# A change to a kernel

A Trainium2 kernel in Tile. Each change is traced through the code before it is run; then its result is given, and at the end why.

## The inputs

From the reference program:

~~~python
D_MODEL = 2048
BATCH = 1
SEQ = 512
DEPTH = 1
CHUNK = 64
Q_BLOCK = 128
EPS = 1e-6
CONV_WIDTH = 1024
CONV_K = 3
MLA_HEADS = 16
Q_LORA = 512
KV_LORA = 512
QK_NOPE = 128
QK_ROPE = 64
V_HEAD = 128
MLA_WIDTH = MLA_HEADS * V_HEAD
ROPE_THETA = 10000.0
MEM_TOKENS = 256
MEM_HEADS = 4
MEM_HEAD_DIM = 256
MEM_WIDTH = MEM_HEADS * MEM_HEAD_DIM
IN_SPLITS = (
    CONV_WIDTH, CONV_WIDTH, CONV_WIDTH, CONV_WIDTH,
    Q_LORA, KV_LORA, QK_ROPE, MLA_WIDTH,
    MEM_WIDTH, MEM_WIDTH,
    D_MODEL, D_MODEL, D_MODEL,
)
IN_WIDTH = sum(IN_SPLITS)
kernel_name = "hybrid_conv_mla_memory_block"
_drawn_inputs = setup_inputs
def setup_inputs(seed: int = 0) -> dict:
    key = jax.random.key(seed)
    ks = jax.random.split(key, 24)
    f32 = jnp.float32
    def w(k, shape, fan_in):
        return jax.random.normal(k, shape, f32) * (fan_in ** -0.5)
    def gain(k, shape):
        return 1.0 + 0.02 * jax.random.normal(k, shape, f32)
    x = jax.random.normal(ks[0], (BATCH, SEQ, D_MODEL), f32)
    offsets = jax.random.randint(ks[1], (BATCH, 1), 0, 64, dtype=jnp.int32) * CHUNK
    positions = (offsets + jnp.arange(SEQ, dtype=jnp.int32)[None, :]).astype(jnp.int32)
    mem = jax.random.normal(ks[2], (BATCH, MEM_TOKENS, D_MODEL), f32)
    L = DEPTH
    return {
        "x": x,
        "positions": positions,
        "mem": mem,
        "norm_g": gain(ks[3], (L, D_MODEL)),
        "w_in": w(ks[4], (L, D_MODEL, IN_WIDTH), D_MODEL),
        "conv_w": w(ks[5], (L, CONV_K, CONV_WIDTH), CONV_K),
        "w_conv_out": w(ks[6], (L, CONV_WIDTH, D_MODEL), CONV_WIDTH),
        "mla_q_norm_g": gain(ks[7], (L, Q_LORA)),
        "w_uq": w(ks[8], (L, Q_LORA, MLA_HEADS * (QK_NOPE + QK_ROPE)), Q_LORA),
        "mla_kv_norm_g": gain(ks[9], (L, KV_LORA)),
        "w_ukv": w(ks[10], (L, KV_LORA, MLA_HEADS * (QK_NOPE + V_HEAD)), KV_LORA),
        "mla_qn_nope_g": gain(ks[11], (L, QK_NOPE)),
        "mla_qn_rope_g": gain(ks[12], (L, QK_ROPE)),
        "mla_kn_nope_g": gain(ks[13], (L, QK_NOPE)),
        "mla_kn_rope_g": gain(ks[14], (L, QK_ROPE)),
        "w_mla_out": w(ks[15], (L, MLA_WIDTH, D_MODEL), MLA_WIDTH),
        "mem_norm_g": gain(ks[16], (L, D_MODEL)),
        "w_mem_kv": w(ks[17], (L, D_MODEL, 2 * MEM_WIDTH), D_MODEL),
        "mem_qn_g": gain(ks[18], (L, MEM_HEAD_DIM)),
        "mem_kn_g": gain(ks[19], (L, MEM_HEAD_DIM)),
        "w_mem_out": w(ks[20], (L, MEM_WIDTH, D_MODEL), MEM_WIDTH),
        "w_o": w(ks[21], (L, D_MODEL, D_MODEL), D_MODEL),
    }
def setup_inputs(seed=0):
    import zlib
    import numpy as np
    out = dict(_drawn_inputs(seed))
    spreads = {}
    factors = {'norm_g': 4.709,
     'mla_q_norm_g': 42.467,
     'mla_kv_norm_g': 50.678,
     'mla_qn_nope_g': 48.624,
     'mla_qn_rope_g': 64.0,
     'mla_kn_nope_g': 49.142,
     'mla_kn_rope_g': 64.0,
     'mem_norm_g': 43.198,
     'mem_qn_g': 44.11,
     'mem_kn_g': 46.175}
    for name, (base, spread) in spreads.items():
        noise = np.random.default_rng([zlib.crc32(name.encode()), seed]).standard_normal(out[name].shape)
        drawn = base * np.exp(spread * noise) if base else spread * noise
        out[name] = __import__('jax').numpy.asarray(drawn.astype(out[name].dtype))
    for name, factor in factors.items():
        out[name] = (out[name] * factor).astype(out[name].dtype)
    return out
~~~

## The kernel

This version passes the check below. Parts that the changes do not touch are left out, as marked.

~~~python
from contextlib import ExitStack
import numpy as np
import concourse.bacc as bacc
import concourse.bass as bass
import concourse.tile as tile
from concourse import mybir
from concourse.bass_utils import run_bass_kernel_spmd
F32 = mybir.dt.float32
F32R = mybir.dt.float32r
I32 = mybir.dt.int32
AF = mybir.ActivationFunctionType
ALU = mybir.AluOpType
AX = mybir.AxisListType
P = 128
S = 512
D = 2048
KB = D // P
NTB = S // P
HS = S // 2
M = 256
EPS = 1e-6
HEADS = 16
NG = HEADS // 2
MLA_SCALE = float(np.float32(192) ** np.float32(-0.5))
MEM_SCALE = 1.0 / 16.0
NEG = -1e30
MAGIC = 12582912.0
KC = 2
# ... lines 29 to 36 stand in the diff
def parts_of(value, bits, n):
    out = []
    for _ in range(n):
        if value == 0.0:
            out.append(0.0)
            continue
        e = int(np.floor(np.log2(value)))
        q = 2.0 ** (e - bits + 1)
        part = np.floor(value / q) * q
        out.append(float(part))
# ... lines 47 to 50 left out
class Lines:
    def __init__(self, pool, small, name):
        self.pool, self.small, self.name = pool, small, name
    def tile(self, shape, dtype, name, tag=None, **kw):
        n = 4 * int(np.prod(shape[1:]))
        if n < LINE:
            return self.small.tile(shape, dtype, name=name, tag=tag or f"{self.name}_{name}",
                                   bufs=4 if tag else 1)
        if n % LINE:
            assert len(shape) == 2
# ... lines 61 to 68 stand in the diff
        es = ExitStack()
        p = es.enter_context(tc.tile_pool(name=name, bufs=bufs, side=side, reuse_waits="tile"))
        return Lines(p, small, name), es.close
    const = Lines(ctx.enter_context(tc.tile_pool(name="const", bufs=1)), small, "const")
    small.tile([P, SMALL_FILL], F32, name="fill")
    top = ctx.enter_context(tc.tile_pool(name="top", bufs=1, side="right"))
    top.tile([P, TOP_FILL], F32, name="topfill")
    dram = ctx.enter_context(tc.tile_pool(name="dram", bufs=1, space=bass.MemoryType.DRAM))
    psum = ctx.enter_context(tc.tile_pool(name="ps", bufs=4, space=bass.MemoryType.PSUM))
    ctx.enter_context(tc.manual_schedule(engines={mybir.EngineType.SP}))
    def bank(tag):
        return psum.tile([P, 512], F32, tag=tag, name=tag)
    def split(src, hi, lo, g=None):
        act.activation(hi, src, AF.Copy, scale=1.0 if g is None else g)
        if g is None:
            vec.tensor_tensor(out=lo, in0=src, in1=r32(hi), op=ALU.subtract)
        else:
            vec.scalar_tensor_tensor(out=lo, in0=src, scalar=g, in1=r32(hi),
                                     op0=ALU.mult, op1=ALU.subtract)
# ... lines 88 to 91 left out
    def rstd_of(ss, n, scale, p, eps=EPS, out=None):
        t = p.tile([P, 8], F32, tag="rs_t", name="rs_t", bufs=2)[:, :n]
        r = p.tile([P, 8], F32, tag="rs_r", name="rs_r", bufs=4)[:, :n] if out is None else out
        vec.tensor_scalar(out=t, in0=ss, scalar1=scale, scalar2=eps, op0=ALU.mult, op1=ALU.add)
        pool.tensor_tensor(out=r, in0=t, in1=mhalf[:, :n], op=ALU.pow)
        return r
    def transpose4(src, tag="aux"):
        b = bank(tag)
        for i, s in enumerate(src):
            nc.tensor.transpose(out=b[:, i * P:(i + 1) * P], in_=s, identity=ident)
        return b
# ... lines 103 to 114 stand in the diff
    qe = const.tile([P, NTB], F32, name="qe")
    kr2 = [const.tile([P, 2], F32, name=f"kr{i}") for i in range(NTB)]
    ke = [const.tile([P, 1], F32, name=f"ke{i}") for i in range(NTB)]
    def g(col):
        return gains[:, col:col + 1]
    def dramt(shape, name):
        return dram.tile(shape, F32, name=name)
    ckvdram = dramt([NTB, P, 512], "ckvdram")
# ... lines 123 to 131 left out
    ring, close_ring = open_pool("ring", "left")
    for tag, n in (("wf", NF), ("w", NW)):
        ring.tile([P, 2, 512], F32, tag=tag, name=tag, bufs=n)
# ... lines 135 to 137 left out
    def open_work(order):
        nonlocal work, close_work
        work, close_work = open_pool("work", "left")
        for tag in order:
            work.tile([P, 2, 512], F32, tag=tag, name=tag, bufs=NQ if tag == "q" else NB1)
    def q(name, dtype=F32):
        return work.tile([P, 2, 512], dtype, tag="q", name=name, bufs=NQ)
# ... lines 145 to 148 left out
    def w(name, dtype=F32):
        wlive[0] += 1
        assert wlive[0] <= NW
        return ring.tile([P, 2, 512], dtype, tag="w", name=name, bufs=NW)
    def w_done(n=1):
        wlive[0] -= n
    def flat(t):
        return t.rearrange("p k n -> p (k n)")
# ... lines 157 to 159 left out
    def forms_of(src, n=1024, cut=False):
        tag, nb = "wf", NF
        if deep[0] is not None:
            deep[0] += 1
            if deep[0] % 5 > 2:
                tag, nb = "w", NW
        hi = ring.tile([P, 2, 512], F32R, tag=tag, name="whi", bufs=nb)
        lo = ring.tile([P, 2, 512], F32R, tag=tag, name="wlo", bufs=nb)
        step = n // 2 if cut else n
        for c in range(0, n, step):
            cols = slice(c, c + step)
            split(flat(src)[:, cols], flat(hi)[:, cols], flat(lo)[:, cols])
        return hi, lo
    loads, place, raws, issued = [], {}, {}, [0]
    AHEAD = 8
    cap, limit = [NW], [None]
    def fetch(key):
        k = place[key]
        while issued[0] < len(loads) and (issued[0] <= k or (issued[0] < min(k + AHEAD, limit[0])
                                                             and wlive[0] < cap[0])):
            kk, src = loads[issued[0]]
# ... lines 181 to 184 left out
    def done(key):
# ... lines 186 to 190 left out
    class Step:
        def __init__(self, forms, parts, after=()):
            self.forms, self.parts, self.after = forms, parts, list(after)
# ... lines 194 to 205 left out
        for _ in gen:
# ... lines 207 to 216 left out
    def f_group(src, B, results, tag):
# ... lines 218 to 223 left out
        def forms(name, c):
            w00, w01, w11, w10 = ((gid, k, c) for k in ("00", "01", "11", "10"))
            if name in ("P1", "P2", "P4"):
                key = {"P1": w00, "P2": w10, "P4": w11}[name]
# ... lines 228 to 245 left out
        def products(ws, name, c):
            slot = SLOT[name]
            first = slot not in bk
            if first:
                bk[slot] = bank(tag)
            hi, lo = (flat(t).rearrange("p (k n) -> p k n", k=4) for t in ws)
# ... lines 252 to 261 left out
    def t_group(src, B, results, lead=False):
# ... lines 263 to 275 left out
        for key, ws in ((("11b", w11),) if lead else (("11", w11), ("00b", w00))) + (("10", w10),):
            for c in range(4):
                to_load((gid, key, c), ws[c])
        def forms(name, c):
            key, other, op, dead = {
# ... lines 281 to 294 left out
        def products(ws, name, c):
            slot = SLOT[name]
            first = slot not in bk
            if first:
                bk[slot] = [bank("acc" if slot in "XW" else "aux") for _ in range(2)]
            hi, lo = ws
# ... lines 301 to 310 left out
    def d_group(src, acts, tag, results, mode="T", nb=4, order=None):
        gid = count[0] = count[0] + 1
        banks, order = [], list(order or range(src.shape[0]))
# ... lines 314 to 319 left out
        def products(ws, c, k):
            if not banks:
                banks.extend(bank(tag) for _ in range(nb))
            hi, lo = ws
            for i in range(nb):
                cols = slice(i * P, (i + 1) * P)
                x = acts[KC * c + k]
                st, sp = c == order[0] and k == 0, c == order[-1] and k == KC - 1
                if mode == "T":
                    mm3(banks[i], (x[0][:, cols], x[1][:, cols]), (hi[:, k], lo[:, k]), st, sp)
                else:
                    mm3(banks[i], (hi[:, k, cols], lo[:, k, cols]), x, st, sp)
        for c in order:
            steps.append(Step(lambda c=c: forms(c),
                              [lambda ws, c=c, k=k: products(ws, c, k) for k in range(KC)],
                              [lambda: results(banks)] if c == order[-1] else []))
    def after(i, f, front=False):
        steps[i].after.insert(0 if front else len(steps[i].after), f)
    def tokens_of(b0, b1, f):
        return {"00": tuple(t[..., :HS] for t in b0), "T1": tuple(t[..., HS:] for t in b0),
                "10": tuple(t[..., :HS] for t in b1), "11": tuple(t[..., HS:] for t in b1),
                "T3": f[0], "T2": f[1], "T4": f[2]}
    def halves(t):
        return t[:, :, :HS], t[:, :, HS:]
    def build_sums(E, O):
        t, t2 = q("t"), q("t2")
        e0, e1 = halves(E)
        o0, o1 = halves(O)
        v = [a_.rearrange("p (k n) -> p k n", k=2) for a_ in (t[:, 0], t[:, 1], t2[:, 0])]
        vec.tensor_tensor(out=v[0], in0=o1, in1=e1, op=ALU.subtract)
        vec.tensor_tensor(out=v[1], in0=v[0], in1=e0, op=ALU.add)
        vec.tensor_tensor(out=v[2], in0=o0, in1=v[1], op=ALU.subtract)
        vec.tensor_tensor(out=e1, in0=e1, in1=e0, op=ALU.subtract)
        fs = []
        for s in (t[:, 0], t[:, 1], t2[:, 0]):
            f = q("f", F32R)
            split(s, f[:, 0], f[:, 1])
            fs.append(f)
        return fs
    def build(B, c, E, O, new_b0, fs=None):
        fs = fs or build_sums(E, O)
        x0 = [new_b0("b0", F32R) for _ in range(2)]
        split(flat(E), flat(x0[0]), flat(x0[1]))
        x1 = [b1() for _ in range(2)]
        split(flat(O), flat(x1[0]), flat(x1[1]))
        for k in range(2):
# ... lines 366 to 384 stand in the diff
        if c:
            vec.tensor_tensor(out=flat(xacc[0]), in0=flat(xacc[0]), in1=flat(sq), op=ALU.add)
        else:
# ... lines 388 to 409 stand in the diff
                c == 0 and k == 0, c == 7 and k == KC - 1)
    crow = []
    krow_ = []
    def kv_results(n):
        if n == 0:
            crow.extend(q("crow") for _ in range(2))
            krow_.append(q("kraw")[:, 0, :NTB * 64].rearrange("p (a b) -> p a b", a=NTB))
        for i, b in enumerate(banks_kv[n]):
            t = crow[i // 2][:, i % 2]
            if n == 0:
                act.activation(t[:, :NK], b[:, :NK], AF.Copy)
            else:
                vec.tensor_copy(t[:, NK:], b[:, :512 - NK])
                act.activation(krow_[0][:, i], b[:, 512 - NK:NK], AF.Copy)
        if n:
# ... lines 425 to 432 stand in the diff
    def make_scale():
        b = bank("aux")
        for i in range(NTB):
            for kk in range(KC):
                nc.tensor.matmul(b[:, i:i + 1], lhsT=xacc[0][:, kk, i * P:(i + 1) * P], rhs=one,
                                 start=kk == 0, stop=kk == KC - 1)
        v = const.tile([P, NTB], F32, name="xv")
        vec.tensor_scalar(out=v, in0=b[:, :NTB], scalar1=1.0 / D, scalar2=EPS, op0=ALU.mult, op1=ALU.add)
        r = const.tile([P, NTB], F32, name="xr")
        pool.tensor_tensor(out=r, in0=v, in1=mhalf[:, :NTB], op=ALU.pow)
        vec.tensor_scalar(out=xe, in0=v, scalar1=EPS, scalar2=None, op0=ALU.mult)
# ... lines 444 to 446 left out
        scale.append(q("scale")[:, 0])
        act.activation(scale[0], b, AF.Copy)
    BX = [None] * 8
    fx = {}
    def normalize(c):
        for j in (c, c + 4):
            for k in range(KC):
                t = xraw[j][:, k]
                vec.scalar_tensor_tensor(out=t, in0=t, scalar=g(G_NORM + KC * j + k), in1=scale[0],
                                         op0=ALU.mult, op1=ALU.mult)
    def sums_x(c):
        fx[c] = build_sums(xraw[c], xraw[c + 4])
    def q_results(banks):
        for i in range(2):
            t = q("cq")
            for j in range(2):
                act.activation(t[:, j], banks[2 * i + j], AF.Copy)
# ... lines 464 to 474 stand in the diff
        if c:
            after(first + 2 * c - 2, lambda c=c: sums_x(c))
    def pair(t):
        return t.rearrange("p (b t) -> p b t", b=2)
    def f_results(consume):
        sc = {}
        def results(name, bk):
            if name == "P1":
                sc["uv"] = q("uv")
            u, v = sc["uv"][:, 0], sc["uv"][:, 1]
            if name == "P1":
                act.activation(u, bk["X"], AF.Copy)
            elif name == "P7":
                act.activation(v, bk["Y"], AF.Copy)
            elif name == "P5":
                vec.tensor_tensor(out=v, in0=bk["Z"], in1=v, op=ALU.add)
            elif name == "P6":
                vec.tensor_tensor(out=u, in0=bk["W"], in1=u, op=ALU.add)
                r1 = q("r1")
                vec.tensor_tensor(out=r1[:, :, :HS], in0=pair(bk["Y"]), in1=pair(u), op=ALU.add)
                vec.tensor_tensor(out=r1[:, :, HS:], in0=pair(u), in1=pair(v), op=ALU.add)
                consume(1, r1)
            elif name == "P3":
                sc["r0"] = q("r0")
                vec.tensor_tensor(out=sc["r0"][:, :, HS:], in0=pair(bk["Z"]), in1=pair(u), op=ALU.add)
            elif name == "P2":
                act.activation(sc["r0"][:, :, :HS], pair(bk["X"]), AF.Copy)
                consume(0, sc["r0"])
        return results
    def z_group(d, n0):
        def consume(half, r):
            act.activation(flat(r), flat(r), AF.Silu)
            nc.scalar.dma_start(two(d, n0 + 2 * half), r)
        return f_results(consume)
    def t_results(put, direct, early=None, add=None, own=True):
        sc, seen = {}, set()
        def results(name, bk):
            seen.add(name)
            if name in ("P1", "P7"):
                k, slot = ("u", "X") if name == "P1" else ("v", "Y")
                sc[k] = q(k)
                for tt in range(2):
                    act.activation(sc[k][:, tt], bk[slot][tt], AF.Copy)
                if early and name == "P7":
# ... lines 519 to 553 left out
    def block_of(grp):
        def at(d, t, n):
            c0 = 1024 * grp + 512 * n
            return d[2 * t:2 * t + 2, :, c0:c0 + 512].rearrange("t p f -> p t f")
        return at
    def rows_group(d, grp, func):
        at = block_of(grp)
        def put(t, n, r):
            if func is not AF.Copy:
                act.activation(flat(r), flat(r), func)
            nc.scalar.dma_start(at(d, t, n), r)
# ... lines 565 to 572 left out
    keep = {}
    def conv_rows(h, second):
        def put(t, n, r):
            if n:
                if second:
                    act.activation(flat(r), flat(r), AF.Silu)
                keep[second, t] = r
            else:
                k = keep[second, t]
                vec.tensor_tensor(out=flat(k), in0=flat(r), in1=flat(k), op=ALU.mult)
# ... lines 583 to 586 left out
        return t_results(put, direct, own=False)
# ... lines 588 to 600 left out
        vec.scalar_tensor_tensor(out=cv, in0=cu[:, 1:S + 1], scalar=g(wc + 1), in1=cv, op0=ALU.mult, op1=ALU.add)
        vec.scalar_tensor_tensor(out=cv, in0=cu[:, 2:S + 2], scalar=g(wc + 2), in1=cv, op0=ALU.mult, op1=ALU.add)
        vec.tensor_tensor(out=cv, in0=bz, in1=cv, op=ALU.mult)
# ... lines 604 to 648 left out
        vec.tensor_scalar(out=v, in0=b[:, :2], scalar1=1.0 / D, scalar2=EPS, op0=ALU.mult, op1=ALU.add)
        pool.tensor_tensor(out=mr, in0=v, in1=mhalf[:, :2], op=ALU.pow)
        vec.tensor_scalar(out=me, in0=v, scalar1=EPS, scalar2=None, op0=ALU.mult)
# ... lines 652 to 662 left out
    def mem_results(grp):
        def keys(banks):
# ... lines 665 to 676 left out
            for f2 in range(2):
# ... lines 678 to 683 left out
                for ff in range(2):
                    f = 2 * f2 + ff
                    hi = P2["kv"].tile([P, M], F32R, name=f"mkh{grp}{f}")
                    lo = P2["kv"].tile([P, M], F32R, name=f"mkl{grp}{f}")
                    split(b[:, ff * M:(ff + 1) * M], hi, lo, g(G_MK + ff))
                    mkT[4 * grp + f] = (hi, lo)
        def values(banks):
            for i, b in enumerate(banks):
                hi = P2["kv"].tile([P, 512], F32R, name=f"mvh{grp}{i}")
                lo = P2["kv"].tile([P, 512], F32R, name=f"mvl{grp}{i}")
                split(b, hi, lo, mr[:, i:i + 1])
                mv[i][grp - 2] = (hi, lo)
# ... lines 696 to 701 left out
    def mem_attend(head):
# ... lines 703 to 711 left out
        vec.tensor_tensor(out=rows, in0=rows, in1=r.unsqueeze(2).to_broadcast([P, NTB, M]), op=ALU.mult)
# ... lines 713 to 720 left out
        for i2 in range(2):
# ... lines 722 to 733 left out
            for ii in range(2):
                act.activation(p[:, ii], sb[:, ii * M:(ii + 1) * M], AF.Exp, scale=MEM_SCALE,
                               bias=nm[:, ii:ii + 1], accum_out=sm[:, ii:ii + 1])
# ... lines 737 to 742 left out
        for j in range(2):
            b = transpose4([t[:, j * P:(j + 1) * P] for t in pr])
            t = pq.tile([P, 2, S], F32R, tag=f"ph{j}", name=f"ph{j}", bufs=2)
            split(b, t[:, 0], t[:, 1])
            pts.append((t[:, 0], t[:, 1]))
# ... lines 748 to 750 left out
        for f in range(2):
            yb = bank("aux")
            c0 = (head % 2) * M + f * P
            for j in range(2):
                v = mv[j][head // 2]
                mm3(yb, (v[0][:, c0:c0 + P], v[1][:, c0:c0 + P]), pts[j], j == 0, j == 1)
# ... lines 757 to 759 left out
    def go(h):
        return lambda: next(heads_m[h], None)
    for s, h in ((0, 0), (1, 0), (2, 1), (8, 0), (9, 1), (11, 0), (12, 1), (14, 1), (16, 0), (17, 2), (18, 3),
                 (19, 2), (24, 2), (25, 3), (27, 2), (28, 3)):
        after(first_m + s, go(h))
    HALF = 32
    lat = {}
# ... lines 767 to 773 stand in the diff
        rgain = pcr.tile([P, 2, 64], F32, name="rgain")
        nc.gpsimd.dma_start(rgain, a["rgain"])
        lat["mask"] = pc.tile([P, S], F32, name="mask")
        nc.gpsimd.dma_start(lat["mask"], a["mask"])
        lat["invd"] = pc.tile([P, 4], F32, name="invd")
        vec.memset(lat["invd"][:, 0:2], 1.0 / 128)
        vec.memset(lat["invd"][:, 2:4], 1.0 / 64)
        lat["zero"] = pc.tile([P, P], F32, name="zero")
        vec.memset(lat["zero"], 0.0)
        pos_f = pcr.tile([P, NTB], F32, name="pos_f")
        vec.tensor_copy(pos_f, pos_i)
        ang = pcr.tile([P, NTB, HALF], F32, name="ang")
        for i in range(NTB):
            vec.tensor_scalar(out=ang[:, i, :], in0=invf, scalar1=pos_f[:, i:i + 1], scalar2=None, op0=ALU.mult)
        T0 = 2.0 * np.pi
# ... lines 789 to 791 left out
        mcount = pcr.tile([P, NTB, HALF], F32, name="mcount")
        kcount = pcr.tile([P, NTB, HALF], F32, name="kcount")
        rough = pcr.tile([P, NTB, HALF], F32, name="rough")
# ... lines 795 to 802 left out
        less(rough, ang, mcount, float(np.float32(sum(mp[3:]))))
# ... lines 804 to 812 left out
        vec.tensor_scalar(out=ang, in0=ang, scalar1=3.1415925, scalar2=-3.1415925, op0=ALU.min, op1=ALU.max)
        sn = pcr.tile([P, NTB, HALF], F32, name="sn")
        cs = pcr.tile([P, NTB, HALF], F32, name="cs")
        act.activation(sn, ang, AF.Sin)
        act.activation(cs, ang, AF.Sin, scale=0.5)
        vec.tensor_tensor(out=cs, in0=cs, in1=cs, op=ALU.mult)
        vec.tensor_scalar(out=cs, in0=cs, scalar1=-2.0, scalar2=1.0, op0=ALU.mult, op1=ALU.add)
        for n, (nm, p) in enumerate((("q", pc), ("k", pcr))):
            ct = p.tile([P, NTB, 64], F32, name="cos" + nm)
            st = p.tile([P, NTB, 64], F32, name="sin" + nm)
# ... lines 823 to 836 left out
        eng.tensor_tensor(out=ta, in0=src, in1=ct, op=ALU.mult)
        eng.tensor_tensor(out=tb[..., lo_], in0=src[..., hi_], in1=st[..., lo_], op=ALU.mult)
        eng.tensor_tensor(out=tb[..., hi_], in0=src[..., lo_], in1=st[..., hi_], op=ALU.mult)
# ... lines 840 to 858 left out
    def key_rotary():
# ... lines 860 to 869 left out
        lat["kr"] = (pc.tile([P, S], F32R, name="krh"), pc.tile([P, S], F32R, name="krl"))
        split(b, *lat["kr"])
    def query_scale():
        p = P2["memq"]
        acc = [p.tile([P, 2, 512], F32, tag="rows", name="cqsq", bufs=2) for _ in range(2)]
        for i in range(2):
            act.activation(flat(acc[i]), flat(lat["q"][i]), AF.Square)
        vec.tensor_tensor(out=flat(acc[0]), in0=flat(acc[0]), in1=flat(acc[1]), op=ALU.add)
# ... lines 878 to 882 left out
        vec.scalar_tensor_tensor(out=qe, in0=b[:, :NTB], scalar=1.0 / 512, in1=xe, op0=ALU.mult, op1=ALU.add)
        vec.tensor_scalar(out=qe, in0=qe, scalar1=EPS, scalar2=None, op0=ALU.mult)
# ... lines 885 to 903 left out
    def chunk_forms(src, n):
        raw = w("raw")
# ... lines 906 to 923 left out
    def dense_steps(banks, src, n, xT, fine=False):
        nch = len(xT) // KC
        for c in range(nch):
            ws = ready_forms.pop() if ready_forms else chunk_forms(src[c], n)
            hi, lo = (flat(t)[:, :KC * n].rearrange("p (k n) -> p k n", k=KC) for t in ws)
            order = [(i, k) for i in range(NTB) for k in range(KC)]
# ... lines 930 to 939 left out
    def keys_values(grp, res, vbank):
# ... lines 941 to 945 left out
        for i, b in enumerate(banks):
# ... lines 947 to 955 left out
            split(bv[:, :, P:], vh, vl, kr2[i][:, 0:1])
            vs.append((vh, vl))
            for h in range(2):
                act.activation(kn[:, i, h], bv[:, h, :P], AF.Copy, scale=r[:, h:h + 1])
        yield
    def queries(grp, res):
# ... lines 962 to 967 left out
        banks = [bank("acc") for _ in range(NTB)]
        yield from dense_steps(banks, a["w_uq"][grp], 384, cqT, grp > 0)
        for i, b in enumerate(banks):
# ... lines 971 to 983 left out
        rotate(vec, qt, qa, qb, cosq.unsqueeze(2).to_broadcast([P, NTB, 2, 64]),
               sinq.unsqueeze(2).to_broadcast([P, NTB, 2, 64]))
        vec.tensor_tensor(out=qd, in0=qa, in1=qb, op=ALU.add)
    def project(grp, res, vbank):
        yield from keys_values(grp, res, vbank)
        yield from queries(grp, res)
    def run(*gens):
        for it in gens:
# ... lines 992 to 997 stand in the diff
    pt3 = []
    for i in range(2):
        pair_ = (pa.tile([P, 256], F32R, name=f"pt3{i}h"), pa.tile([P, 256], F32R, name=f"pt3{i}l"))
        for t in pair_:
            act.activation(t[:, :P], zero, AF.Copy)
        pt3.append(pair_)
    def attend(head, h, qrb, res):
        kn, vs, qn, qd = res["k"], res["v"], res["qn"], res["qd"]
        z = pa.tile([P, S], F32, tag="z", name="z", bufs=3)
        nc.gpsimd.dma_start(z, zdram[head])
        def feat(src, tag, gcol):
            b = transpose4(src)
            hi = pa.tile([P, S], F32R, tag=tag + "h", name=tag + "h", bufs=2)
            lo = pa.tile([P, S], F32R, tag=tag + "l", name=tag + "l", bufs=2)
            split(b, hi, lo, g(gcol))
            return hi, lo
        kT = feat([kn[:, i, h] for i in range(NTB)], "kT", G_KN)
        qT = feat([qn[:, i, h] for i in range(NTB)], "qT", G_QN)
        if h == 0:
            b = transpose4([qd[:, i].rearrange("p a b -> p (a b)") for i in range(NTB)])
            for own, other in ((slice(0, 64), slice(64, P)), (slice(64, P), slice(0, 64))):
                t = pa.tile([P, S], F32R, tag="qr", name="qr", bufs=2)
                act.activation(t[own], b[own], AF.Copy)
                vec.tensor_tensor(out=t[other], in0=b[own], in1=r32(t[own]), op=ALU.subtract)
                qrb.append(t)
        qr = qrb[h]
        yield
        ps = []
        for i in range(NTB):
# ... lines 1027 to 1029 left out
            sb = bank("aux")
# ... lines 1031 to 1037 left out
            vec.tensor_tensor_reduce(out=s, in0=sb[:, :wd], in1=mask[:, S - wd:], op0=ALU.add, op1=ALU.min,
                                     scale=-MLA_SCALE, scalar=3e38, accum_out=mx)
            sm = pa.tile([P, 1], F32, tag="sm", name="sm", bufs=4)
            act.activation(s, s, AF.Exp, scale=-1.0, bias=mx, accum_out=sm)
# ... lines 1042 to 1047 left out
        for j in range(NTB):
# ... lines 1049 to 1052 left out
            if j < 3:
                hi = pa.tile([P, S - q0], F32R, tag=f"pth{j}", name=f"pth{j}", bufs=2)
                lo = pa.tile([P, S - q0], F32R, tag=f"ptl{j}", name=f"ptl{j}", bufs=2)
                split(b[:, q0:], hi, lo)
            else:
                hi, lo = pt3[head % 2]
# ... lines 1059 to 1063 left out
        for j, (q0, hi, lo) in enumerate(pts):
            mm3(yb[:, q0:], (vs[j][0][:, h], vs[j][1][:, h]), (hi, lo), j == 0, j == NTB - 1)
        vec.tensor_tensor(out=z, in0=yb, in1=z, op=ALU.mult)
# ... lines 1067 to 1082 left out
    def act_cut(n0, c, acts, raw, new, free=None):
        hi, lo = new("acth", F32R), new("actl", F32R)
        split(flat(raw), flat(hi), flat(lo))
        acts.extend((hi[:, k], lo[:, k]) for k in range(2))
    def act_hooks(n0, first):
        acts, raw = [], {}
# ... lines 1089 to 1096 left out
    def gated(grp, b, results, more=None):
        tiles = {}
        def at(d, t):
            return d[2 * t:2 * t + 2, :, 512 * grp:512 * (grp + 1)].rearrange("t p f -> p t f")
# ... lines 1101 to 1132 left out
    def mla_group(grp):
        at = block_of(grp)
        gate = {}
        def early(t, n):
            gate[t, n] = q("g")
            nc.gpsimd.dma_start(gate[t, n], at(gdram[2], t, n))
        def store(t, n, r):
            nc.gpsimd.dma_start(at(mdram, t, n), r, accum_op=ALU.add)
        def put(t, n, r):
            vec.tensor_tensor(out=flat(r), in0=flat(r), in1=flat(gate[t, n]), op=ALU.mult)
            store(t, n, r)
        def direct(x, r):
            for tt in range(2):
                vec.tensor_tensor(out=r[:, tt], in0=x[tt], in1=gate[0, 0][:, tt], op=ALU.mult)
            store(0, 0, r)
        return t_results(put, direct, early)
    for grp in range(2):
        t_group(a["w_mla_out"][grp], BA, mla_group(grp), lead=grp == 0)
    BO, ready = [None] * 8, {}
    def conv_results(grp, t, at, tiles):
        m = tiles["m", t]
        vec.tensor_tensor(out=flat(m), in0=flat(m), in1=flat(tiles["g", t]), op=ALU.add)
        ready[grp, t] = m
    def turn(grp):
        E, O = q("E"), q("O")
        for f in range(4):
            b = transpose4([ready[grp, i // 2][:, i % 2, f * P:(f + 1) * P] for i in range(4)],
                           "aux" if grp % 2 else "acc")
            act.activation((O if f % 2 else E)[:, f // 2], b, AF.Copy)
        build(BO, grp, E, O, blk)
    first_c = len(steps)
    acts_c = act_hooks(8, first_c)
    for grp in range(4):
        load, multiply = gated(grp, 1, conv_results, mdram)
        d_group(a["w_conv_out"][grp], acts_c, "aux" if grp % 2 else "acc", multiply)
        after(first_c + 4 * grp + 1, load)
    after(first_c + 15, free_acts, True)
    def out_group(grp):
        at = block_of(grp)
        xs = {}
        def early(t, n):
            xs[t, n] = q("x")
            nc.gpsimd.dma_start(xs[t, n], at(a["x"], t, n))
        def put(t, n, r):
            nc.scalar.dma_start(at(out, t, n), r)
# ... lines 1178 to 1184 stand in the diff
    for grp in range(4):
        after(first_c + 4 * grp + (4 if grp < 3 else 5), lambda grp=grp: turn(grp))
    deep[0] = None
    limit[0] = len(loads)
    cap[0] = NW - 4
    for c in range(4):
        raw = w("araw")
        nc.sync.dma_start(raw, two(adram, 2 * c))
        act_cut(0, c, acts, raw, blk if c < 2 else w)
        w_done()
# ... lines 1195 to 1200 stand in the diff
    open_work(("b1", "q"))
    run_all(late_steps)
    close_work()
    close_h()
    close_ring()
def chunks(w, cols):
    w = np.concatenate([w[:, c0:c0 + n] for c0, n in cols], axis=1) if len(cols) > 1 else \
        w[:, cols[0][0]:cols[0][0] + cols[0][1]]
    k, n = w.shape
    return np.ascontiguousarray(
        w.reshape(k // (P * KC), KC, P, n).transpose(0, 2, 1, 3)).reshape(k // (P * KC), P, KC * n)
def groups(w, c0, total, n=512):
    return np.stack([chunks(w, [(c0 + i * n, n)]) for i in range(total // n)])
def two_by_two(w, cols, near=False):
    w = np.concatenate([w[:, c0:c0 + n] for c0, n in cols], axis=1)
    if near:
        w = w.reshape(8, 2, P, 512).transpose(1, 0, 2, 3)
    w = w.reshape(2, 2, 4, P, 2, HS)
    w = np.stack([w[k, :, :, :, n] for k, n in ((0, 0), (0, 1), (1, 1), (1, 0))])
    return np.ascontiguousarray(w.transpose(0, 1, 3, 2, 4)).reshape(8, P, 4 * HS)
def two_by_two_t(w, near=False):
# ... lines 1222 to 1224 left out
    w = np.stack([w[k, :, :, :, n] for k, n in ((0, 0), (0, 1), (1, 1), (1, 0))])
    return np.ascontiguousarray(w.transpose(0, 1, 3, 2, 4)).reshape(16, P, KC * 512)
def per_partition(v):
    return np.asarray(v).reshape(-1, P).T
def layout(inp):
    i = {k: np.asarray(v) for k, v in inp.items()}
    w_in = i["w_in"][0]
    a = {}
    a["memT"] = np.ascontiguousarray(i["mem"][0].reshape(M, KB, P).transpose(2, 1, 0))
    a["xT"] = np.ascontiguousarray(i["x"][0].reshape(S, KB, P).transpose(2, 1, 0))
    a["pos"] = np.ascontiguousarray(i["positions"][0].reshape(NTB, P).T)
    cw = i["conv_w"][0].reshape(3, 8, P).transpose(2, 1, 0).reshape(P, 24)
    a["gains"] = np.ascontiguousarray(np.concatenate(
# ... lines 1238 to 1240 left out
    a["rgain"] = np.ascontiguousarray(np.broadcast_to(
        np.stack([i["mla_qn_rope_g"][0], i["mla_kn_rope_g"][0]])[None], (P, 2, 64)))
    a["ident"] = np.eye(P, dtype=np.float32)
# ... lines 1244 to 1268 left out
def kernel(**inputs):
    arrays = layout(inputs)
    nc = bacc.Bacc("TRN2", target_bir_lowering=False, num_devices=1)
    aps = {k: nc.dram_tensor(f"in_{k}", v.shape, mybir.dt.from_np(v.dtype), kind="ExternalInput").ap()
# ... lines 1273 to 1278 left out
~~~

## The check

Each version is built for the chip and then run in the instruction-level simulator with its race detector on. The run must end, and the outputs must be finite and agree with the reference within bounds. A version can fail by a data race, a semaphore race, a deadlock, NaN or inf, wrong values, a read of memory that it has not written, or a refusal by the build. The simulator fills memory that was never written with NaN and refuses most reads of bytes that still belong to an earlier tile. Tile gives a tile its slot at its first write; tiles of one tag take their slots in the order in which the code first writes them, while other ready work may be reordered; a deadlock over slots is found when the kernel is built.

## Change 1, to the kernel above

~~~diff
--- before.py
+++ after.py
@@ -29,8 +29,9 @@
 ORDER_FIRST = "ppppp0p0p0p1p1p0p1"
 ORDER = "pp0Lppp01pp01pp01p"
 ORDER_LAST = "0p0p1pLp0p1p0p1p1"
+WARM = 5
 LINE = 512
-SMALL_FILL = 56
+SMALL_FILL = 64
 TOP_FILL = 120
 G_NORM, G_MEM, G_Q, G_KV, G_QN, G_KN, G_MQ, G_MK, G_CONV, G_END = (
     0, 16, 32, 36, 40, 41, 42, 44, 46, 70)
@@ -61,8 +62,152 @@
             full = [shape[0], -(-n // LINE) * LINE // 4]
             return self.pool.tile(full, dtype, name=name, tag=tag or name, **kw)[:, :shape[1]]
         return self.pool.tile(shape, dtype, name=name, tag=tag or name, **kw)
+class Op:
+    __slots__ = ("eng", "occ", "lat", "call", "preds", "succs", "tiles", "left", "at", "prio", "gets", "idx", "dep", "kind")
+class Player:
+    QUEUES = {"tensor": "PE", "vector": "DVE", "scalar": "ACT", "gpsimd": "POOL", "sync": "SP"}
+    def __init__(self, nc):
+        self.nc, self.ops = nc, None
+        for n in self.QUEUES:
+            setattr(self, n, Queue(self, getattr(nc, n), self.QUEUES[n]))
+    def start(self):
+        self.ops, self.access, self.first, self.kept = [], {}, {}, set()
+    def add(self, eng, call, kind, writes, reads):
+        op = Op()
+        op.eng, op.call, op.idx, op.kind = eng, call, len(self.ops), kind
+        op.occ, op.lat = cost(eng, kind, writes, reads)
+        op.preds, op.succs, op.gets, op.tiles = set(), [], [], []
+        for ap, store in [(a, False) for a in reads] + [(a, True) for a in writes]:
+            t = ap.tensor
+            lo = ap.offset
+            hi = lo + sum(s * (n - 1) for s, n in list(ap.ap)[1:]) + 1
+            if t.name.startswith("out"):
+                continue
+            for o, l, h, st in self.access.setdefault(t.name, []):
+                if (store or st) and l < hi and lo < h and o is not op:
+                    op.preds.add(o)
+            self.access[t.name].append((op, lo, hi, store))
+            if getattr(t, "cap_key", None) is not None and ap.space != bass.MemoryType.DRAM:
+                if t.name not in self.first:
+                    self.first[t.name] = (op, str(t.cap_key), t.tag_meta.bufs)
+                    op.gets.append(t.name)
+                if t.name not in op.tiles:
+                    op.tiles.append(t.name)
+        for o in op.preds:
+            o.succs.append(op)
+        self.ops.append(op)
+    def order(self, kept):
+        ops = self.ops
+        for op in reversed(ops):
+            op.prio = op.occ + max((s.prio for s in op.succs), default=0.0)
+        use, queue, free = {}, {}, {}
+        for op in ops:
+            for t in op.tiles:
+                use[t] = use.get(t, 0) + 1
+        for t, (op, key, bufs) in self.first.items():
+            queue.setdefault(key, [])
+            free.setdefault(key, [0.0] * bufs)
+            if self.access[t][0][3]:
+                queue[key].append(t)
+            else:
+                op.gets.remove(t)
+                free[key].pop()
+        for op in ops:
+            op.left, op.dep = len(op.preds), 0.0
+        clock = dict.fromkeys(self.QUEUES.values(), 0.0)
+        ready = {e: [] for e in clock}
+        for op in ops:
+            if not op.left:
+                ready[op.eng].append(op)
+        out, last = [], {}
+        low = 0
+        done = [False] * len(ops)
+        while len(out) < len(ops):
+            while low < len(ops) and done[low]:
+                low += 1
+            best = None
+            for e, c in ready.items():
+                for op in c:
+                    if op.idx > low + REACH:
+                        continue
+                    at = max(clock[e], op.dep)
+                    need = {}
+                    for t in op.gets:
+                        key = self.first[t][1]
+                        n = need.get(key, 0)
+                        if queue[key][n] != t or len(free[key]) <= n:
+                            at = None
+                            break
+                        at = max(at, sorted(free[key])[n])
+                        need[key] = n + 1
+                    if at is None:
+                        continue
+                    rank = (max(at, clock[e] + SLACK), self.rank(op))
+                    if best is None or rank < best[0]:
+                        best = rank, op, at
+            _, op, at = best
+            op.at = at
+            for t in op.gets:
+                key = self.first[t][1]
+                queue[key].pop(0)
+                free[key].remove(min(free[key]))
+            clock[op.eng] = at + op.occ
+            for t in op.tiles:
+                last[t] = max(last.get(t, 0.0), at + op.lat + SEM)
+                use[t] -= 1
+                if not use[t] and not kept(t):
+                    free[self.first[t][1]].append(last[t])
+            ready[op.eng].remove(op)
+            done[op.idx] = True
+            far = op.kind == "dma_start"
+            for s in op.succs:
+                s.dep = max(s.dep, at + (op.lat + SEM if far or s.eng != op.eng else op.occ))
+                s.left -= 1
+                if not s.left:
+                    ready[s.eng].append(s)
+            out.append(op)
+        return sorted(out, key=lambda o: o.at)
+    def rank(self, op):
+        return op.idx
+    def play(self, tc, kept=lambda t: False):
+        out = self.order(kept)
+        self.ops = None
+        E = mybir.EngineType
+        with tc.manual_schedule(engines={E.PE, E.DVE, E.Activation, E.Pool, E.SP}):
+            for op in out:
+                op.call()
+        return out
+class Queue:
+    def __init__(self, player, real, eng):
+        self.player, self.real, self.eng = player, real, eng
+    def __getattr__(self, kind):
+        f = getattr(self.real, kind)
+        def call(*args, **kw):
+            if self.player.ops is None:
+                return f(*args, **kw)
+            aps = [(k, v) for k, v in list(enumerate(args)) + list(kw.items()) if hasattr(v, "tensor")]
+            writes = [v for k, v in aps if k in (0, "out", "accum_out")]
+            reads = [v for k, v in aps if k not in (0, "out", "accum_out")]
+            self.player.add(self.eng, lambda: f(*args, **kw), kind, writes, reads)
+        return call
+SEM, SLACK, REACH = 0.05, 0.0, 10 ** 6
+def cost(eng, kind, writes, reads):
+    n = max(int(np.prod(a.shape[1:])) for a in (writes[:1] if kind != "tensor_reduce" else reads))
+    if kind == "dma_start":
+        return {"SP": (0.45, 3.0), "ACT": (0.37, 2.5), "POOL": (0.6, 3.0)}[eng]
+    if eng == "PE":
+        occ = 0.109 if kind == "transpose" else max(n, 136) / 2250
+        return occ, occ + 0.163
+    if eng == "ACT":
+        occ = 0.0009 * n + (0.045 if reads[0].space != bass.MemoryType.PSUM else 0.02)
+        occ += 0.09 * (len(reads) > 1) + 0.1 * (len(writes) > 1)
+        return occ, occ + 0.1
+    if eng == "POOL":
+        return 0.33 + 0.165 * n, 0.35 + 0.165 * n
+    occ = n / 960 + 0.067 + 0.06 * (kind == "scalar_tensor_tensor")
+    return occ, occ + 0.085
 def body(ctx, tc, a, out):
-    nc = tc.nc
+    nc = Player(tc.nc)
     act, vec, pool = nc.scalar, nc.vector, nc.gpsimd
     small = ctx.enter_context(tc.tile_pool(name="small", bufs=1))
     def open_pool(name, side="left", bufs=1):
@@ -103,12 +248,10 @@
     gains = const.tile([P, G_END], F32, name="gains")
     nc.scalar.dma_start(gains, a["gains"])
     ident = const.tile([P, P], F32, name="ident")
-    nc.scalar.dma_start(ident, a["ident"])
     mhalf = const.tile([P, 8], F32, name="mhalf")
     vec.memset(mhalf, -0.5)
     one = const.tile([P, 1], F32, name="one")
     vec.memset(one, 1.0)
-    act.activation(one, one, AF.Copy)
     xe = const.tile([P, NTB], F32, name="xe")
     mr = const.tile([P, 2], F32, name="mr")
     me = const.tile([P, 2], F32, name="me")
@@ -366,19 +509,25 @@
             B[2 * c + k] = tokens_of([t[:, k] for t in x0], [t[:, k] for t in x1],
                                      [(f[:, 0, k * HS:(k + 1) * HS], f[:, 1, k * HS:(k + 1) * HS]) for f in fs])
     open_work(("q", "b1"))
+    early = ExitStack()
+    early.enter_context(tc.manual_schedule(engines={mybir.EngineType.Activation}))
+    warm, wb = q("warm")[:, 0], bank("acc")
+    vec.memset(warm[:, :HS], 0.0)
+    for _ in range(WARM):
+        nc.tensor.matmul(wb[:, :HS], lhsT=warm[:, :P], rhs=warm[:, :HS], start=True, stop=True)
     xraw, hx = [None] * 8, [None] * KB
     xacc = []
-    def x_chunk(c):
+    def x_load(c):
         t = xraw[c] = q("xraw")
         hi, lo = (blk("xhi"), blk("xlo")) if c < 4 else (b1("xhi"), b1("xlo"))
-        if c == 0:
-            for k in range(KC):
+        for k in range(KC):
+            hx[KC * c + k] = (hi[:, k], lo[:, k])
+            if c == 0:
                 nc.sync.dma_start(t[:, k], a["xT"][:, k])
-        else:
+        if c:
             nc.sync.dma_start(t, a["xT"][:, KC * c:KC * (c + 1)])
-        for k in range(KC):
-            split(t[:, k], hi[:, k], lo[:, k], g(G_NORM + KC * c + k))
-            hx[KC * c + k] = (hi[:, k], lo[:, k])
+    def x_split(c, k):
+        split(xraw[c][:, k], *hx[KC * c + k], g(G_NORM + KC * c + k))
     def x_squares(c):
         sq = q("sq")
         act.activation(flat(sq), flat(xraw[c]), AF.Square)
@@ -388,22 +537,36 @@
             xacc.append(sq)
     NK = 288
     banks_kv = {}
+    def first_forms():
+        raw, src = w("raw"), a["w_ckv0"][0]
+        for c0 in (0, NK):
+            nc.scalar.dma_start(flat(raw)[:, c0:c0 + NK], src[:, c0:c0 + NK])
+        nc.scalar.dma_start(ident, a["ident"])
+        act.activation(one, one, AF.Copy)
+        x_load(0)
+        x_split(0, 0)
+        r = forms_of(raw, NK)
+        x_split(0, 1)
+        split(*(flat(t)[:, NK:2 * NK] for t in (raw, *r)))
+        w_done()
+        return r
     def kv_forms(n, c):
+        if n + c == 0:
+            return first_forms()
         if n == 0:
-            x_chunk(c)
+            x_load(c)
+            for k in range(KC):
+                x_split(c, k)
         raw = w("raw")
-        src = a[f"w_ckv{n}"][c]
-        for c0 in range(0, 2 * NK, NK if c == 0 else 2 * NK):
-            c1 = c0 + (NK if c == 0 else 2 * NK)
-            nc.sync.dma_start(flat(raw)[:, c0:c1], src[:, c0:c1])
-        r = forms_of(raw, 2 * NK, c == 0)
+        nc.sync.dma_start(flat(raw)[:, :2 * NK], a[f"w_ckv{n}"][c])
+        r = forms_of(raw, 2 * NK)
         w_done()
         return r
     def kv_products(ws, n, c):
         if c == 0:
             banks_kv[n] = [bank("acc" if n else "aux") for _ in range(NTB)]
         hi, lo = (flat(t)[:, :2 * NK].rearrange("p (k n) -> p k n", k=2) for t in ws)
-        for i, k in ([(i, k) for k in range(KC) for i in range(NTB)] if c == 0 else
+        for i, k in ([(i, k) for k in range(KC) for i in range(NTB)] if n + c == 0 else
                      [(i, k) for i in range(NTB) for k in range(KC)]):
             x, cols = hx[KC * c + k], slice(i * P, (i + 1) * P)
             mm3(banks_kv[n][i][:, :NK], (x[0][:, cols], x[1][:, cols]), (hi[:, k], lo[:, k]),
@@ -425,8 +588,7 @@
             for i in range(2):
                 nc.scalar.dma_start(two(ckvdram, 2 * i), crow[i])
             nc.scalar.dma_start(krdram, krow_[0])
-    for n in range(2):
-        for c in range(8):
+    for n, c in [(n, c) for c in range(2) for n in range(2)] + [(n, c) for n in range(2) for c in range(2, 8)]:
             steps.append(Step(lambda n=n, c=c: kv_forms(n, c), [lambda ws, n=n, c=c: kv_products(ws, n, c)],
                               [lambda n=n: kv_results(n)] if c == 7 else []))
     scale = []
@@ -464,11 +626,12 @@
             nc.scalar.dma_start(two(cqdram, 2 * i), t)
     first = len(steps)
     for c in range(8):
-        after(c, lambda c=c: x_squares(c))
-    after(7, make_scale)
+        after(c + 2, lambda c=c: x_squares(c))
+    after(5, early.close)
+    after(9, make_scale)
     for c in range(4):
-        after(9 + c, lambda c=c: normalize(c))
-    after(13, lambda: sums_x(0))
+        after(10 + c, lambda c=c: normalize(c))
+    after(14, lambda: sums_x(0))
     d_group(a["w_cq"], hx, "aux", q_results, "F", order=(0, 4, 1, 5, 2, 6, 3, 7))
     for c in range(4):
         after(first + 2 * c + 1, lambda c=c: build(BX, c, xraw[c], xraw[c + 4], blk, fx[c]), True)
@@ -767,7 +930,7 @@
     def rotary_tables():
         pc, pcr = P2["lat"], P2["latrow"]
         tabs = {}
-        pos_i = pcr.tile([P, NTB], I32, name="pos_i")
+        pos_i = pcr.tile([P, P], I32, name="pos_i")[:, :NTB]
         nc.gpsimd.dma_start(pos_i, a["pos"])
         invf = pcr.tile([P, HALF], F32, name="invf")
         nc.gpsimd.dma_start(invf, a["invf"])
@@ -992,6 +1155,7 @@
             if it is not None:
                 next(it, None)
     deep[0] = 0
+    nc.start()
     res0 = {}
     run_all(queries(0, res0))
     run_all(keys_values(0, res0, "aux"))
@@ -1178,7 +1342,7 @@
         def direct(x, r):
             for tt in range(2):
                 vec.tensor_tensor(out=r[:, tt], in0=x[tt], in1=xs[0, 0][:, tt], op=ALU.add)
-            put(0, 0, r)
+                nc.scalar.dma_start(at(out, 0, 0)[:, tt], r[:, tt])
         return t_results(put, direct, early, lambda t, n: xs[t, n])
     for grp in range(2):
         t_group(a["w_o"][grp], BO, out_group(grp), lead=grp == 0)
@@ -1195,6 +1359,13 @@
     late_steps = run_range(first_o, len(steps))
     a0, a1 = prev
     run(*[{"p": late_steps, "L": late, "0": a0, "1": a1}[c] for c in ORDER_LAST])
+    ends = {}
+    for t, (op, key, bufs) in nc.first.items():
+        ends.setdefault(t.rsplit("_", 1)[0], []).append(t)
+    keep = {t.tensor.name for t in raws.values()}
+    for n, c in (("whi", 1), ("wlo", 1), ("acc", 4), ("acth", 99), ("actl", 99)):
+        keep.update(ends[n][-c:])
+    nc.play(tc, keep.__contains__)
     close_p()
     close_a()
     P2["close_lat"]()
~~~

### Trace

1. Hunks in order.
   - Constants: `WARM = 5`; `SMALL_FILL` 56 to 64.
   - New `Op`, `Player`, `Queue`, `cost`: record instructions after `nc.start()`, order them in Python, emit them in `play`.
   - `nc = Player(tc.nc)`: every `act`, `vec`, `pool` call goes through `Queue`.
   - The `ident` load and the `one` activation leave the constants block.
   - Warm matmuls on a "q" tile and an "acc" bank; ACT in manual order; `x_chunk` becomes `x_load` and `x_split`.
   - `first_forms`: split loads on the ACT queue for the first chunk.
   - kv steps reordered; hooks moved.
   - `pos_i` becomes a 512-byte tile of `latrow`.
   - `nc.start()` before the first `queries`; `nc.play` after the last `run`.
   - `out_group.direct` stores each half as it is made.

2. Space. `SMALL_FILL` adds 8 × 4 = 32 bytes. `pos_i` was [P, 4] int32, 16 bytes padded to 32, in `small`; at [P, P] it is 512 bytes, and `n < LINE` is false, so it leaves `small`. The `small` total stays equal. `latrow` gains 512 bytes; its total cannot be formed from the printed lines. The DMA and `tensor_copy(pos_f, pos_i)` both see the same four columns, so the padding is never read.

3. Warm-up. `vec.memset(warm[:, :HS], 0.0)` writes columns 0..255. The matmuls read `warm[:, :P]` and `warm[:, :HS]`, all inside that range. Each output is 256 fp32 in one bank with start=True; nobody reads `wb`. Could the next owner of this "acc" slot inherit bits? `kv_products` opens with start at `c == 0 and k == 0`, and `start` clears the bank's bits according to the Trainium skill's PSUM page. Closed.

4. First chunk. `raw` is loaded as [0,288) and [288,576). `forms_of(raw, NK)` splits [0,288); `split(*(flat(t)[:, NK:2 * NK] for t in (raw, *r)))` passes raw, hi, lo in that order and fills [288,576). `kv_products` reads `[:, :2 * NK]`, all written. `x_load(0)` sets `hx[0]`, `hx[1]` before either `x_split`, and both splits precede the return.

5. `ident` and `one` moved later. `ident` is loaded in the first step's forms; `one` keeps its memset and is read in `make_scale` after step 9. The printed transposes lie in functions run from steps or later. Any instruction emitted earlier would be in an omitted line.

6. Step order. The list gives 0:(0,0), 1:(1,0), 2:(0,1), 3:(1,1), 4..9:(0,2..7), 10..15:(1,2..7). Step 1 reads `hx[0..1]` from step 0; step 3 reads `hx[2..3]` from step 2. Groups n=0 and n=1 are now open together: four "aux" and four "acc" banks, eight in all, never one bank twice. `x_squares(c)` runs after step c+2: c=0 after 2, c=1 after 3, c=7 after 9, each no earlier than its load. Step 9's list is `kv_results(0)`, `x_squares(7)`, `make_scale`, so the aux banks are evacuated before `make_scale` asks for one. `normalize(0)` after 10 overwrites `xraw[0]` and `xraw[4]` in place; both were split and squared by then. `first` is still 16. In "q", the warm tile's last reader is the fifth matmul, so it returns its slot.

7. Manual ACT order ends with `after(5, early.close)`. Does the fixed order create a cycle? ACT and SP both follow program order, and the printed producers precede their consumers there. No cycle shows.

8. Recording. `call` closes over its own `f`, `args`, `kw`. `writes` takes argument 0, `out`, `accum_out`, matching the printed calls: positional `activation`, `matmul`, `dma_start`, keyword `transpose(out=...)`. Same-engine successors get `at + op.occ`, which exceeds `at`, so sorting by `at` preserves every recorded edge. Accumulating DMA stores are stores, hence ordered against other accesses of their range.

9. Slots in `order`. A new tile must be at the head of its key's queue and find an entry in `free`; a tile first accessed by a read removes one slot. Tiles needed after the section are passed in `keep`: `raws`, last "whi", "wlo", four "acc", all "acth", "actl". Because all five engines are emitted by one time-sorted list, slot waits point backward in that list. Rebinding `keep` replaces the dict of `conv_rows`; remaining steps are the rest of the mem-out groups and the mla, conv-out and out groups, which do not use it.

10. Are edges complete? `lo = ap.offset` and `hi` sums only `list(ap.ap)[1:]`; the partition dimension is dropped. In `attend`, `t[own]`, `b[own]`, `t[other]` start at partition 0 or 64. If `offset` counts partition × row, `t[64:]` has range [32768, 33280), disjoint from a full-height read in [0,512). For the first `qr` tile, the write `t[other]` on partitions 64..127 would then have no edge to the matmul that reads all rows.

11. Following step 10. Second tile: `act.activation(t[64:], b[64:])` may lack an edge from the transposes, but it must take its "qr" slot after the first tile, whose first write reads `b[0:64]` and does have that edge. Its subtract writes partitions 0..63, range [0,512), so its matmuls are held. First tile: the ACT write on 0..63 holds the matmul; the DVE subtract does not. The subtract becomes ready no later than the matmul; on equal `at` the lower index, the subtract, wins. It loses only if DVE's clock is ahead of PE's at that moment. The score matmuls stand after a `yield`, behind other PE work, and the nope product needs `qT`'s low half, an earlier DVE write. The order inside the score bank is in the omitted lines. The fault is possible, not certain.

12. DRAM ranges. `two(adram, 2 * c)` loads start at the same block offsets as the stores and span both blocks through the kept dimension, so a store recorded to those blocks would have its store-to-load edge. Heads 14 and 15, still running at `prev`, store to blocks beyond 0..7.

13. `out_group.direct`: `at(out, 0, 0)[:, tt]` takes [P, 512] and `r[:, tt]` the same, just written by the add before it. Both halves are stored, once each.

14. Weighing. The early reorder closes on every printed line. The riskiest access is the full-height read of the first `qr` tile; the tie rule on `idx` and the earlier `qT` subtract make the right order likely, without forcing it. A failure there would be a read before its write. `latrow`'s growth of 512 bytes and the reach of `Player` over omitted calls are lesser risks. The forecast is a pass with real doubt.

Verdict before the run: it passes the check (chance of passing: 64 in 100).

### Result

The version deadlocked.

~~~text
DeadlockException: Deadlock detected!
Tile raw_11726 (needed by I-12973, InstDMACopy from kernel.py::191) is waiting for a slot of tag 'w' of pool 'ring' (bufs=10); all of that tag's slots are held by raw_11581, raw_11658, raw_11691, whi_11437, whi_11451, whi_11596, whi_11659, wlo_11438, wlo_11452, wlo_11597.
Tile aux_11394 (needed by I-12852, InstMatmult from kernel.py::191) is waiting for a slot of tag 'aux' (without tag= or offset=, a tile's tag is its name) of pool 'ps' (bufs=4); all of that tag's slots are held by aux_11384, aux_11389, aux_11440, aux_11498.
If the tiles on a line above must be live at the same time, raise bufs= for their tag or give some of them another tag.
  line 1446, in kernel: with tile.TileContext(nc, schedule_with_timeline_sim=True) as tc, ExitStack() as ctx:
~~~

## Trying a fix

The message shows PE waiting to open `aux_11394` while the likely later `aux_11440` and `aux_11498` hold slots; SP waits for `w`, whose ten slots are held. In `add`, only the first recorded access of a tile enters `op.gets`, and `op.preds` grows only on overlapping ranges. `transpose4` writes four disjoint quarters of a bank. When the first quarter waits in `order` for the queue head and a free slot, the other three carry neither condition, so they may be chosen earlier. Played, such a quarter is the real first write and takes a slot out of turn. The new recorder set this off. Each later access needs an edge from the opening one; `add` serves every tag. Step 10's partition offset loses edges likewise, so on-chip offsets are reduced to the row.

~~~diff
--- before.py
+++ after.py
@@ -81,4 +81,6 @@
             t = ap.tensor
             lo = ap.offset
+            if getattr(t, "cap_key", None) is not None and ap.space != bass.MemoryType.DRAM:
+                lo %= int(np.prod(t.shape[1:]))
             hi = lo + sum(s * (n - 1) for s, n in list(ap.ap)[1:]) + 1
             if t.name.startswith("out"):
@@ -92,4 +94,6 @@
                     self.first[t.name] = (op, str(t.cap_key), t.tag_meta.bufs)
                     op.gets.append(t.name)
+                elif self.first[t.name][0] is not op:
+                    op.preds.add(self.first[t.name][0])
                 if t.name not in op.tiles:
                     op.tiles.append(t.name)
~~~

The opening access now precedes every other access of its tile, so the played list claims slots as `order` counted them, and half-partition writes of `qr` hold their readers. All edges still run from a lower to a higher index, so they form no cycle, and no space total moves. Remaining risks are a tile partly written before `nc.start()`, slots taken across engines in another order than the list, and a wrong `keep` set. Chance of passing: 66 in 100.

The patched version passed the check.

The run confirms that the two edits together remove the deadlock; they were not tested apart, and the patched version was not run on a chip. The edge to the opening access cures the fault. It also orders more than the slots need: a tile written before `nc.start()` already has its slot, yet all its later accesses now wait for its first recorded reader. That the played list claims slots as `order` counted them holds for a tag whose tiles are opened on one engine. Where two engines open tiles of one tag, as with `raw` and `whi` under "w", the later tile can still get the smaller `at` and be sorted first, and this remains the risk that the try names. The `lo %=` hunk is not proven: it restores edges between partition halves, but also orders accesses to different partitions of the same columns, which is more order than those need. In DRAM, `list(ap.ap)[1:]` still drops dimension 0, a place to mend.

## Why change 1 failed

The deciding rule, slot at the first write actually emitted, is Tile's; the missing edge is in the code. An overlap test orders accesses to shared bytes, while a slot belongs to the whole tile, so writes that share no bytes must still follow the one that claims the slot. `transpose4` also stands in the passing kernel; there no `Player` reordered its writes. Which overtaking write took each slot is not named by the message, and the wait for tag "w" is likely secondary, since PE reads the whi and wlo tiles.

On a chip. The build stops while the instructions are being ordered, so no program exists and nothing reaches a chip.

The trace in hindsight. Step 9 went wrong: "Because all five engines are emitted by one time-sorted list, slot waits point backward in that list." It assumed that the recorded first access is also the first one emitted. Trying one `transpose4` with `free` empty shows transposes 1 to 3 still eligible, because `for t in op.gets:` tests slots for one op only. Step 14 carried the same assumption on when it ranked the read of `qr` as the riskiest access and left the slots out.

Step 8 was right only about recorded edges. Step 10 asked whether edges are complete but tested partitions alone, not disjoint columns. Its partition suspicion is a separate possible fault that no run tested by itself; the patched version removes it by reducing the offset to the row. Step 12 claimed that such DRAM edges would be found, yet `two` is not printed and `list(ap.ap)[1:]` drops dimension 0 there too, which the patched version leaves as it was.

To carry over. When a change reorders recorded instructions and models slots by a tile's first access, check that, for each tile that takes its slot there, no other write of the tile can be emitted before that one, including writes to disjoint columns that share no bytes with it.
